# A change to a kernel

A Trainium2 kernel in raw Bass. Each change is traced through the code before it is run; then its result is given, and at the end why.

## The inputs

From the reference program:

~~~python
D_MODEL = 1024
BATCH = 1
SEQ = 512
DEPTH = 2
HEAD_DIM = 64
FOX_HEADS = (3 * D_MODEL) // (8 * HEAD_DIM)
FOX_WIDTH = FOX_HEADS * HEAD_DIM
DIFF_QK_DIM = 32
DIFF_V_DIM = 2 * DIFF_QK_DIM
DIFF_HEADS = D_MODEL // (4 * DIFF_V_DIM)
DIFF_WIDTH = DIFF_HEADS * DIFF_V_DIM
SGU_HEAD_DIM = 64
SGU_WIDTH = D_MODEL - FOX_WIDTH - DIFF_WIDTH
SGU_HEADS = SGU_WIDTH // SGU_HEAD_DIM
CHUNK = 128
Q_BLOCK = 128
IN_COLS = 3 * FOX_WIDTH + FOX_HEADS + 3 * DIFF_WIDTH + 2 * SGU_WIDTH
D_FF = 2816
ALPHA = (2 * DEPTH) ** 0.25
BETA = (8 * DEPTH) ** -0.25
LN_EPS = 1e-5
NEG_INF = -1e30
kernel_name = 'hybrid_fox_diff_sgu_macaron_deepnorm'
_drawn_inputs = setup_inputs
def setup_inputs(seed: int = 0) -> dict:
    key = jax.random.key(seed)
    ks = jax.random.split(key, 32)
    L, D, F = DEPTH, D_MODEL, D_FF
    def nrm(k, shape, scale):
        return jax.random.normal(k, shape, jnp.float32) * scale
    def gain(k, shape):
        return 1.0 + nrm(k, shape, 0.02)
    return {
        'x': nrm(ks[0], (BATCH, SEQ, D), 1.0),
        'ffn_a_w_gate': nrm(ks[1], (L, D, F), D ** -0.5),
        'ffn_a_w_up': nrm(ks[2], (L, D, F), D ** -0.5),
        'ffn_a_w_down': nrm(ks[3], (L, F, D), BETA * F ** -0.5),
        'norm_a_g': gain(ks[4], (L, D)),
        'norm_a_b': nrm(ks[5], (L, D), 0.02),
        'w_in': nrm(ks[6], (L, D, IN_COLS), D ** -0.5),
        'fox_f_bias': jax.random.uniform(ks[7], (L, FOX_HEADS), jnp.float32, 1.0, 4.0),
        'diff_lambda_q1': nrm(ks[8], (L, DIFF_QK_DIM), 0.1),
        'diff_lambda_k1': nrm(ks[9], (L, DIFF_QK_DIM), 0.1),
        'diff_lambda_q2': nrm(ks[10], (L, DIFF_QK_DIM), 0.1),
        'diff_lambda_k2': nrm(ks[11], (L, DIFF_QK_DIM), 0.1),
        'diff_norm_g': gain(ks[12], (L, DIFF_WIDTH)),
        'sgu_norm_g': gain(ks[13], (L, SGU_WIDTH)),
        'sgu_norm_b': nrm(ks[14], (L, SGU_WIDTH), 0.02),
        'sgu_w_s': nrm(ks[15], (L, SGU_HEADS, CHUNK, CHUNK), CHUNK ** -0.5),
        'sgu_b_s': 1.0 + nrm(ks[16], (L, SGU_HEADS, CHUNK), 0.1),
        'w_out': nrm(ks[17], (L, D, D), BETA * D ** -0.5),
        'norm_m_g': gain(ks[18], (L, D)),
        'norm_m_b': nrm(ks[19], (L, D), 0.02),
        'ffn_b_w_gate': nrm(ks[20], (L, D, F), D ** -0.5),
        'ffn_b_w_up': nrm(ks[21], (L, D, F), D ** -0.5),
        'ffn_b_w_down': nrm(ks[22], (L, F, D), BETA * F ** -0.5),
        'norm_b_g': gain(ks[23], (L, D)),
        'norm_b_b': nrm(ks[24], (L, D), 0.02),
    }
def setup_inputs(seed=0):
    import zlib
    import numpy as np
    out = dict(_drawn_inputs(seed))
    spreads = {}
    factors = {'diff_lambda_q1': 2.923,
     'diff_lambda_k1': 7.174,
     'diff_lambda_q2': 3.924,
     'diff_lambda_k2': 3.282,
     'diff_norm_g': 22.378,
     'sgu_norm_g': 32.903,
     'sgu_norm_b': 33.629,
     'sgu_b_s': 2.892}
    for name, (base, spread) in spreads.items():
        noise = np.random.default_rng([zlib.crc32(name.encode()), seed]).standard_normal(out[name].shape)
        drawn = base * np.exp(spread * noise) if base else spread * noise
        out[name] = __import__('jax').numpy.asarray(drawn.astype(out[name].dtype))
    for name, factor in factors.items():
        out[name] = (out[name] * factor).astype(out[name].dtype)
    return out
~~~

## The kernel

This version passes the check below. Parts that the changes do not touch are left out, as marked.

~~~python
from contextlib import ExitStack
import math
import numpy as np
import concourse.bass as bass
from concourse import mybir
ALU = mybir.AluOpType
ACT = mybir.ActivationFunctionType
F32 = mybir.dt.float32
F32R = mybir.dt.float32r
BF16 = mybir.dt.bfloat16
AX = mybir.AxisListType
P = 128
L = 2
D = 1024
S = 512
F = 2816
NT = S // P
NC = D // P
NPAIR = F // P // 2
HD = 64
FOX_H, DIFF_H, SGU_H = 6, 4, 6
FOX_W, DIFF_W, SGU_W = FOX_H * HD, DIFF_H * HD, SGU_H * HD
FOX_P, DIFF_P = FOX_H // 2, DIFF_H // 2
# ... lines 24 to 31 left out
NAT_COLS = [C_Z, C_Z + 256, C_Z + 512, C_FV, C_FV + 256, C_DV]
NPROJ = len(NAT_COLS) // 2
F_AT = C_FF - NAT_COLS[4]
SLOT = 2 * D
BODIES = FOX_P + DIFF_P
A_FFN, A_NAT, A_QK, A_WO, A_FFN2, A_ALL = (int(x) for x in np.cumsum([0, NPAIR, NPROJ, BODIES, 1, NPAIR]))
B_FFN, B_NAT, B_WO, B_FFN2, B_ALL = (int(x) for x in np.cumsum([0, NPAIR, NPROJ, 2, NPAIR]))
# ... lines 39 to 41 left out
Y_WO, Y_FFN2, Y_ALL = NPAIR, NPAIR + 1, 2 * NPAIR + 1
# ... lines 43 to 47 left out
HALF = S // 2
HALF_BANKS = [(2, 3, 4, 5), (6, 7, 4, 5)]
def build(nc, x_in, a_w, b_w, d_w, gb_row, gb_col, mix_row, mix_col, ws_in, lamv, out):
    ctx = ExitStack()
    with ctx:
        def sb(name, shape, dt=F32):
            return ctx.enter_context(nc.sbuf_tensor(name, shape, dt))
        def sem(name):
            return ctx.enter_context(nc.semaphore(name))
        bank = [ctx.enter_context(nc.psum_tensor(f"bank{i}", [P, 512], F32)) for i in range(8)]
        raw = {s: sb(f"raw{s}", [P, SLOT]) for s in "ABD"}
        whi = {s: sb(f"whi{s}", [P, SLOT], F32R) for s in "ABD"}
        wlo = {s: sb(f"wlo{s}", [P, SLOT], F32R) for s in "ABD"}
        xhi = sb("xhi", [P, NC, S], F32R)
        xlo = sb("xlo", [P, NC, S], F32R)
        res = sb("res", [P, NT, D])
        nat = sb("nat", [P, NT, D])
        s32 = sb("s32", [P, 4, 512])
        hl = sb("hl", [P, 9, 512], F32R)
# ... lines 67 to 70 left out
        mixc = sb("mixc", [P, SGU_H])
# ... lines 72 to 81 left out
        half = sb("half", [P, 4 * DIFF_H])
# ... lines 83 to 117 left out
        hi_ok = {s: sem(f"hi_ok_{s}") for s in "ABD"}
        lo_ok = {s: sem(f"lo_ok_{s}") for s in "ABD"}
# ... lines 120 to 135 left out
        x32_ok = sem("x32_ok")
        xhi_ok = sem("xhi_ok")
        x_ok = sem("x_ok")
# ... lines 139 to 151 left out
        nat_free = {s: sem(f"nat_free_{s}") for s in "AB"}
# ... lines 153 to 171 left out
        glo_ok = sem("glo_ok")
        sgu_done = sem("sgu_done")
        sgu_out = sem("sgu_out")
        q_done = sem("q_done")
        qhi_ok = sem("qhi_ok")
        khi_ok = sem("khi_ok")
        qk_ok = sem("qk_ok")
        qw_hi_ok = sem("qw_hi_ok")
        qw_ok = sem("qw_ok")
# ... lines 181 to 219 left out
        x32 = [s32[:, c // 2, (c % 2) * HALF:(c % 2) * HALF + HALF] for c in range(NC)]
# ... lines 221 to 232 left out
        Y_DIFF, Y_SGU = FOX_W, FOX_W + DIFF_W
        block = ctx.enter_context(nc.Block())
        @block.sync
        def _(sp):
            w_in_dram = {"A": a_w, "B": b_w, "D": d_w}
            def fill(s, n):
                if isinstance(n, int) and n == 0:
                    sp.dma_start(raw[s][:, :], w_in_dram[s][0, :, :]).then_inc(landed[s], 16)
                    return
                sp.wait_ge(lo_ok[s], n)
                sp.dma_start(raw[s][:, :], w_in_dram[s][bass.ds(n, 1), :, :].rearrange("a p n -> (a p) n")).then_inc(landed[s], 16)
            def norm_params(q):
                sp.dma_start(gbc[:, :, :], gb_col[bass.ds(q, 1), :, :, :].rearrange("a p g c -> (a p) g c")).then_inc(gbc_landed, 16)
                sp.dma_start(gbr[:, :, :], gb_row[bass.ds(q, 1), :, :].broadcast_to([P, 2, D])).then_inc(gbr_landed, 16)
            def ffn(l, f):
# ... lines 248 to 255 left out
                sp.wait_ge(x32_ok, (q + 1) * 2 * NC)
                sp.wait_ge(res_ok, q + 1)
                norm_params(q + 1)
            sp.dma_start(nat[:, 0:2, :], x_in[:, 0:2, :]).then_inc(x_landed, 16)
# ... lines 260 to 263 left out
            with sp.Fori(0, L) as l:
# ... lines 265 to 268 left out
                sp.dma_start(mixc[:, :], mix_col[bass.ds(l, 1), :, :].rearrange("a p n -> (a p) n")).then_inc(mix_landed, 16)
# ... lines 270 to 272 left out
                sp.wait_ge(x_ok, (3 * l + 2) * 2 * NC)
# ... lines 274 to 278 left out
                sp.wait_ge(x32_ok, (3 * l + 2) * 2 * NC)
# ... lines 280 to 288 left out
            for n, t in enumerate((1, 2, 3, 0)):
# ... lines 290 to 293 left out
                sp.dma_start(out[:, t, :], nat[:, t, :]).then_inc(out_done, 16)
            sp.wait_ge(out_done, 16 * NT)
        @block.gpsimd
        def _(pool):
# ... lines 298 to 345 left out
            def scale_gain(q):
                pool.wait_ge(gbr_landed, 16 * q + 16)
                for w in range(2):
                    g.tensor_tensor(gbr[:, w, :], gbr[:, w, :], alpha[:, :].broadcast_to([P, D]), ALU.mult).then_inc(rs_step, 1)
            def residual(l, j):
# ... lines 351 to 355 left out
                for t in range(NT):
                    g.tensor_tensor(res[:, t, :], nat[:, t, :], gbr[:, 0, :], ALU.mult).then_inc(rs_step, 1)
                for t in range(NT):
                    pool.wait_ge(rs_step, s0 + 3 + t)
                    ins = g.tensor_tensor(res[:, t, :], res[:, t, :], gbr[:, 1, :], ALU.add)
                    ins.then_inc(*((rs_step, 1) if t < NT - 1 else (res_ok, 1)))
                g.memset(idle[:, 2:3], 0.0).then_inc(rs_step, 1)
            def root(v, out_, in_, step, k, ready, n_):
                g.tensor_tensor(v, in_, eps[:, :].broadcast_to([P, n_]), ALU.add).then_inc(step, 1)
                pool.wait_ge(step, k)
                g.tensor_tensor(out_, v, half[:, 0:n_], ALU.pow).then_inc(ready, 1)
            def norm(l, j):
                q = 3 * l + j
                for h in range(NT):
                    t = slice(h, h + 1)
# ... lines 371 to 373 left out
                    g.tensor_tensor(nmr0[:, t], mv[:, t, 0], rstd[:, t], ALU.mult).then_inc(nmr_step, 1)
                    pool.wait_ge(nmr_step, NT * q + h + 1)
                    g.tensor_tensor(nmr[:, t], nmr0[:, t], mone[:, :], ALU.mult).then_inc(nmr_ok, 1)
            pool.wait_ge(x_landed, 16)
            wait_here()
            with pool.Fori(0, L) as l:
# ... lines 380 to 382 left out
                norm(l, 0)
                residual(l, 1)
                pool.wait_ge(ws_landed, 16 * l + 16)
                wait_here()
                g.affine_select(out=wsr, in_=wsr, compare_op=ALU.is_ge, fill=0.0, base=0,
# ... lines 388 to 393 stand in the diff
                    root(dve_[:, c], drs[:, c], dms[:, c], dve_ok, l * DIFF_P + p + 1, drs_ok, STEPS)
                scale_gain(3 * l + 2)
                norm(l, 1)
                residual(l, 2)
                norm(l, 2)
            pool.wait_ge(gbr_landed, 16 * 3 * L + 16)
            pool.wait_ge(za_ok, 3 * 3 * L + 1)
            g.tensor_tensor(nat[:, 0, :], nat[:, 0, :], gbr[:, 0, :], ALU.mult).then_inc(fin_pool, 1)
            pool.wait_ge(fin_pool, 1)
            g.tensor_tensor(nat[:, 0, :], nat[:, 0, :], gbr[:, 1, :], ALU.add).then_inc(fin_pool, 1)
        @block.scalar
        def _(act):
            a = nc.scalar
            def split(s, n):
                act.wait_ge(landed[s], n * 16 + 16)
                a.activation(whi[s][:, :], raw[s][:, :], ACT.Copy).then_inc(hi_ok[s], 1)
            def split_half(n, h, step):
                if h == 0:
                    act.wait_ge(landed["A"], n * 16 + 16)
                t = slice(h * D, h * D + D)
                a.activation(whi["A"][:, t], raw["A"][:, t], ACT.Copy).then_inc(step, 1)
            def turn_z(q, b_fill):
                act.wait_ge(gbc_landed, 16 * q + 16)
                for h in range(2):
                    for c in range(NC):
                        act.wait_ge(turned, q * NC + h * NT + c // 2 + 1)
                        if h == 1:
                            act.wait_ge(x_ok, q * 2 * NC + c + 1)
                        b = bank[HALF_BANKS[h][c // 2]]
                        a.activation(x32[c], b[:, (c % 2) * HALF:(c % 2) * HALF + HALF], ACT.Identity, bias=gbc[:, 1, c:c + 1],
                                     scale=gbc[:, 0, c:c + 1]).then_inc(x32_ok, 1)
                    if h == 0:
                        act.wait_ge(x2_landed, 16)
                        normalise(q, (2,))
                        split("B", b_fill)
# ... lines 429 to 433 left out
            def ffn(l, f):
                turn_z(3 * l + 2 * f, l * B_ALL + f * B_FFN2)
                def pair(i, last):
# ... lines 437 to 441 left out
                    a.activation(silu["A"], bank[0][:, :], ACT.Silu).then_inc(silu_ok["A"], 1)
# ... lines 443 to 464 left out
            with act.Fori(0, L) as l:
                ffn(l, 0)
                turn_z(3 * l + 1, l * B_ALL + B_NAT)
                for j in range(NPROJ):
                    for s in "AB":
                        k = 2 * j + (s == "B")
                        if s == "A":
                            act.wait_ge(used["A"], l * AU_ALL + A_NAT + j + 1)
                        else:
                            act.wait_ge(used["B"], l * BU_ALL + B_NAT + j + 1)
# ... lines 475 to 480 left out
                        for t in range(NT):
                            src = bank[t + (4 if s == "B" else 0)]
                            if k == 0:
                                a.activation(nat[:, t, Y_SGU:Y_SGU + 256], src[:, 0:256], ACT.Gelu_apprx_tanh).then_inc(nat_free[s], 1)
                            elif k == 1:
                                a.activation(nat[:, t, Y_SGU + 256:Y_SGU + SGU_W], src[:, 0:128], ACT.Gelu_apprx_tanh)
                                a.activation(nat[:, t, 0:128], src[:, 128:256], ACT.Gelu_apprx_tanh).then_inc(nat_free[s], 1)
                            elif k == 2:
                                a.activation(nat[:, t, 128:SGU_W], src[:, 0:256], ACT.Gelu_apprx_tanh).then_inc(nat_free[s], 1)
# ... lines 490 to 498 left out
                        if k == 4:
# ... lines 500 to 504 left out
                            a.activation(ghi, nat[:, :, 0:SGU_W], ACT.Copy).then_inc(ghi_ok, 1)
                act.wait_ge(cum_done, l + 1)
                a.activation(brow[0:FOX_H, :], bank[0][0:FOX_H, :], ACT.Copy).then_inc(chi_ok, 1)
                split("B", l * B_ALL + B_WO)
                act.wait_ge(y_done, (l * Y_ALL + Y_WO) * 8)
                split("D", l * D_ALL + D_WO)
                def query(body, b):
                    act.wait_ge(q_done, body + 1)
                    a.activation(qhi, bank[6][:, :], ACT.Copy, scale=qscale[:, bass.ds(b, 1)]).then_inc(qhi_ok, 1)
                def key(b):
                    act.wait_ge(used["A"], l * AU_ALL + A_QK + b + 1)
                    a.activation(khi, bank[7][:, :], ACT.Copy).then_inc(khi_ok, 1)
                def heads(b, d, carry, last):
# ... lines 518 to 530 left out
                    def p_hi(k):
# ... lines 532 to 535 left out
                        a.activation(pthi[k % 2][:, 0:w], bank[4 + k % 2][:, 0:w], ACT.Copy).then_inc(pthi_ok, 1)
# ... lines 537 to 562 left out
                def y_hi(i):
                    act.wait_ge(yt_done, l * NC + i + 1)
                    c = ([e[0] for e in EARLY] + LATE)[i]
                    b = 6 + i % 2 if i < len(EARLY) else i - len(EARLY)
                    a.activation(xhi[:, c, :], bank[b][:, :], ACT.Copy).then_inc(ythi_ok, 1)
# ... lines 568 to 580 left out
                split("A", l * A_ALL + A_FFN2)
# ... lines 582 to 584 left out
        def _(pe):
# ... lines 586 to 594 left out
            def w(s, lo, n):
                return whi[s][:, lo:lo + n], wlo[s][:, lo:lo + n]
            def x(c, lo=0, n=S):
                return xhi[:, c, lo:lo + n], xlo[:, c, lo:lo + n]
            def turn_z(q, h, y):
                for t in range(2):
# ... lines 601 to 606 left out
                    for i in range(NT):
                        b = HALF_BANKS[h][i]
                        if t == 0 and (b >= 6 or h == 0 and b >= 4):
                            pe.wait_ge(y_free, y * 8 + b - 3)
                        elif t == 0 and h == 1:
                            pe.wait_ge(x32_ok, q * 2 * NC + 2 * i + 2)
                        for c in (2 * i, 2 * i + 1):
                            lo = (c % 2) * HALF + t * P
# ... lines 615 to 624 stand in the diff
                        pe.wait_ge(x_ok, q * 2 * NC + h * NC + c + 1)
                        ins = chunk(h, c)
                ins.then_inc(used["A"], 1)
            def outputs(y, parts):
                def part(o, n):
                    stat, slot, off, _ = parts[n]
                    t, hf = divmod(o, 2)
                    if n == 0:
                        pe.wait_ge(y_free, y * 8 + o + 1)
                    ins = product(bank[4 + o % 4][:, :], [(stat(t), w(slot, off + hf * 512, 512))],
                                  start=(n == 0), stop=(n == 1))
                    if n == 1:
# ... lines 637 to 644 stand in the diff
                    part(o, 0)
                    part(o, 1)
            def ffn(l, f):
                def gate_up(s, i, halved=False):
                    n = l * A_ALL + f * A_FFN2 + i if s == "A" else l * B_ALL + f * B_FFN2 + i
                    it = l * 2 * NPAIR + f * NPAIR + i
                    b = 0 if s == "A" else 2
                    def chunk(h, c):
                        lo, n_ = (0, S) if h is None else (h * HALF, HALF)
                        for g in range(2):
# ... lines 655 to 665 stand in the diff
                def down(i):
                    it = l * 2 * NPAIR + f * NPAIR + i
                    pe.wait_ge(lo_ok["D"], l * D_ALL + f * D_FFN2 + i + 1)
                    waits = {"A": lambda r: pe.wait_ge(h_ok["A"], it + 1) if r == 0 else None,
                             "B": lambda r: pe.wait_ge(h_ok["B"], it * 2 + r + 1)}
                    outputs(l * Y_ALL + f * Y_FFN2 + i,
                            [(lambda t, s=s: (hhi[s][:, t * P:t * P + P], hlo[s][:, t * P:t * P + P]), "D", k * D, waits[s])
                             for k, s in enumerate("AB")])
                gate_up("A", 0, True)
                with pe.Fori(0, NPAIR - 1) as i:
# ... lines 676 to 678 left out
                gate_up("B", NPAIR - 1)
                down(NPAIR - 1)
            def project(l, b):
                n = l * A_ALL + A_QK + b
                for g in range(2):
                    if g == 0 and not (isinstance(b, int) and b == 0):
                        pe.wait_ge(qw_ok, l * BODIES + b)
                    else:
                        pe.wait_ge(lo_ok["A"], n + 1)
                    k = 0
                    for c in range(NC):
                        (shi, slo), (mhi, mlo) = w("A", (g * NC + c) * P, P), x(c)
                        for a_, b_ in ((shi, mhi), (shi, mlo), (slo, mhi)):
                            k += 1
                            ins = t_.matmul(bank[6 + g][:, :], a_, b_, start=(k == 1), stop=(k == 3 * NC))
                            if k == 3 * NC:
                                ins.then_inc(*((used["A"], 1) if g else (q_done, 1)))
                            yield
            def turn_y(l, i):
                early = i < len(EARLY)
                c = EARLY[i][0] if early else LATE[i - len(EARLY)]
                if early and i >= 2:
                    pe.wait_ge(yt_ok, l * NC + i - 1)
                b = 6 + i % 2 if early else i - len(EARLY)
                for t in range(NT):
                    ins = t_.transpose(bank[b][:, t * P:t * P + P], nat[:, t, c * P:c * P + P], ident[:, :])
                ins.then_inc(yt_done, 1)
            def early_output(l, u, parts):
                t, hf = divmod(u, 2)
                for n in parts:
# ... lines 709 to 711 left out
                    ins = product(bank[6 + u % 2][:, :], [(x(c, t * P, P), w(s, off + hf * 512, 512))],
# ... lines 713 to 715 left out
            def early(l):
# ... lines 717 to 719 left out
                pe.wait_ge(yt_ok, l * NC + len(EARLY))
                pe.wait_ge(lo_ok["A"], l * A_ALL + A_WO + 1)
                pe.wait_ge(lo_ok["B"], l * B_ALL + B_WO + 1)
                pe.wait_ge(lo_ok["D"], l * D_ALL + D_WO + 1)
# ... lines 724 to 727 left out
            def heads(l, b, d, carry, last):
                body = l * BODIES + b
                K = body * STEPS
                maps = 1 if d is None else 2
                KD = None if d is None else (l * DIFF_P + d) * STEPS
                rows = HD // maps
                def scores(k):
                    hh, t = divmod(k, NT)
# ... lines 736 to 741 stand in the diff
                        product(bank[i][:, 0:n_], [((qhi[r:r + rows, t * P:t * P + P], qlo[r:r + rows, t * P:t * P + P]),
                                                    (khi[r:r + rows, 0:n_], klo[r:r + rows, 0:n_]))], stop=False)
                        t_.matmul(bank[i][:, 0:n_], sel[0:65, hh, :], brow[0:65, 0:n_], start=False, stop=False)
                        t_.matmul(bank[i][:, t * P:n_], identb[:, :], maskb[:, :], start=False, stop=True).then_inc(s_done[m], 1)
                def turn_p(k):
# ... lines 747 to 751 left out
                    if k >= 2 or carry:
# ... lines 753 to 755 left out
                    for e in range(t + 1):
                        ins = t_.transpose(bank[4 + k % 2][:, e * P:e * P + P], s32[:, 2 * (k % 2), e * P:e * P + P], ident[:, :])
                    ins.then_inc(pt_done, 1)
                def values(k):
                    hh, t = divmod(k % STEPS, NT)
                    pe.wait_ge(pt_ok, K + k + 1)
                    vc = (b - 1 if k < 0 else b) * 2 * HD + hh * HD
                    both = bank[4 + k % 2][:, 0:2 * HD].rearrange("p (a n) -> p a n", a=2)
                    for e in range(t + 1):
                        t_.matmul(both, pthi[k % 2][:, e * P:e * P + P], vals[:, e, :, bass.ds(vc, HD)],
                                  start=(e == 0), stop=(e == t), skip_group_check=True)
                        ins = t_.matmul(both[:, 0, :], ptlo[k % 2][:, e * P:e * P + P], vhi[:, e, bass.ds(vc, HD)],
                                        start=False, stop=(e == t), skip_group_check=True)
                    ins.then_inc(pv_done, 1)
                between = early(l) if last else project(l, b + 1)
                def fill(i):
                    for _ in range(1 if last else FILL[i]):
                        next(between, None)
                for k in range(STEPS):
                    if k == 0:
                        if carry:
# ... lines 777 to 784 left out
                    if k == STEPS - 1 and not last:
# ... lines 786 to 793 left out
                    if k >= 2 or carry:
                        values(k - 2)
                if last:
# ... lines 797 to 802 left out
            t_.transpose(bank[0][:, 0:P], ident[:, :], ident[:, :])
            with pe.Fori(0, L) as l:
                ffn(l, 0)
                def natural(s, j, halved=False):
                    def chunk(h, c):
                        for t in range(NT) if h is None else (2 * h, 2 * h + 1):
# ... lines 809 to 819 stand in the diff
                natural("A", 0, True)
                with pe.Fori(0, NPROJ - 1) as j:
                    natural("B", j)
                    natural("A", j + 1)
                natural("B", NPROJ - 1)
                pe.wait_ge(nat_free["A"], l * NT * NPROJ + NT * NPROJ)
                pe.wait_ge(lf_ok, l + 1)
                for b in range(NT):
# ... lines 828 to 833 stand in the diff
                    o = bank[1 + h // 2][:, (h % 2) * 256:(h % 2) * 256 + 256].rearrange("p (c n) -> p c n", c=NT)
                    ins = product(o, [((wshi[:, h * P:h * P + P], wslo[:, h * P:h * P + P]),
# ... lines 836 to 846 stand in the diff
                    heads(l, p + 1, None, True, False)
                for d in range(DIFF_P):
                    heads(l, FOX_P + d, d, True, d == DIFF_P - 1)
                for u in (6, 7):
                    early_output(l, u, range(2))
                t_.transpose(bank[2][:, 0:P], ident[:, :], ident[:, :]).then_inc(wo_b_done, 1)
# ... lines 853 to 857 left out
                pe.wait_ge(lo_ok["B"], l * B_ALL + B_WO + 2)
                pe.wait_ge(o_ok, (l + 1) * BODIES * STEPS)
                pe.wait_ge(wo_free, l * 8 + 8)
                outputs(l * Y_ALL + Y_WO,
                        [(lambda t, c=c: x(c, t * P, P), "B", k * D,
                          lambda r, k=k: pe.wait_ge(yt_ok, l * NC + len(EARLY) + k + 1) if r == 0 else None)
                         for k, c in enumerate(LATE)])
                ffn(l, 1)
        @block.vector
        def _(dve):
            v = nc.vector
            def f32(ap):
                return ap.bitcast(F32)
# ... lines 871 to 891 stand in the diff
                            last = NT - 1
                            v.tensor_scalar(nat[:, last, :], res[:, last, :], mv[:, last, 0:1], rstd[:, last:last + 1],
                                            ALU.subtract, ALU.mult).then_inc(zd_ok, 1)
                    if h == 0:
                        split("B", b_fill)
            def accumulate(o, b, scale, step):
                t, hf = divmod(o, 2)
                r = res[:, t, hf * 512:hf * 512 + 512]
                v.scalar_tensor_tensor(out=r, in0=bank[b][:, :], scalar=scale, in1=r,
                                       op0=ALU.mult, op1=ALU.add).then_inc(step, 1)
            def add(y, o, scale):
                dve.wait_ge(y_done, y * 8 + o + 1)
                accumulate(o, 4 + o % 4, scale, y_free)
            def add_outputs(y, scale):
                dve.wait_ge(y_free, y * 8 + 4)
                for o in range(8):
                    add(y, o, scale)
            def last_outputs(l, j, y, scale):
                q = 3 * l + j
                dve.wait_ge(y_free, y * 8 + 4)
                for half in range(2):
                    for i in range(5):
                        if i < 4:
# ... lines 915 to 920 stand in the diff
                            if hf == 1:
                                dve.wait_ge(st_ok, q * 8 + o + 1)
# ... lines 923 to 929 stand in the diff
                    dve.wait_ge(silu_ok["A"], it + 1)
                    dve.wait_ge(hhi_ok["A"], it)
                    v.tensor_tensor(h32["A"], silu["A"], bank[1][:, :], ALU.mult).then_inc(h32_ok["A"], 1)
                    split("A", l * A_ALL + f * A_FFN2 + i + 1)
                    dve.wait_ge(hhi_ok["A"], it + 1)
                    v.tensor_tensor(hlo["A"], h32["A"], f32(hhi["A"]), ALU.subtract).then_inc(h_ok["A"], 1)
                    for h in range(2):
                        t = slice(h * 256, h * 256 + 256)
                        dve.wait_ge(silu_ok["B"], it * 2 + h + 1)
                        v.tensor_tensor(h32["B"][:, t], silu["B"][:, t], bank[3][:, t], ALU.mult).then_inc(h32_ok["B"], 1)
                    for h in range(2):
                        t = slice(h * 256, h * 256 + 256)
                        dve.wait_ge(hhi_ok["B"], it * 2 + h + 1)
                        v.tensor_tensor(hlo["B"][:, t], h32["B"][:, t], f32(hhi["B"][:, t]), ALU.subtract).then_inc(h_ok["B"], 1)
                with dve.Fori(0, NPAIR - 1) as i:
                    pair(i)
                    dve.wait_ge(res_ok, 3 * l + 2 * f + 1)
                    add_outputs(l * Y_ALL + f * Y_FFN2 + i, 0.5)
                    split("B", l * B_ALL + f * B_FFN2 + i + 1)
                pair(NPAIR - 1)
                last_outputs(l, 2 * f, l * Y_ALL + f * Y_FFN2 + NPAIR - 1, 0.5)
# ... lines 951 to 958 left out
            v.tensor_tensor(lamp[:, :, :, 0, :], lamp[:, :, :, 0, :], lamp[:, :, :, 1, :], ALU.mult).then_inc(lam_step, 1)
            dve.wait_ge(lam_step, 1)
            v.tensor_reduce(lams[:, :, :], lamp[:, :, :, 0, :], AX.X, ALU.add).then_inc(lam_step, 1)
            dve.wait_ge(lame_ok, 1)
            v.tensor_tensor(nlam[:, :], lame[:, :, 1], lame[:, :, 0], ALU.subtract).then_inc(lam_step, 1)
            dve.wait_ge(lam_step, 3)
            dve.wait_ge(const_ok, CONSTS)
            v.tensor_tensor(nlam[:, :], nlam[:, :], ilam[:, :], ALU.subtract).then_inc(lam_step, 1)
            dve.wait_ge(pos_ok, 1)
            v.tensor_copy(brow[64:65, :], s32[64:65, 0, :]).then_inc(pos_ok, 1)
# ... lines 969 to 975 stand in the diff
                split("A", l * A_ALL + A_NAT + 1)
                split("B", l * B_ALL + B_NAT + 1)
                split("A", l * A_ALL + A_NAT + 2)
                dve.wait_ge(nat_free["B"], l * NT * NPROJ + NT)
                dve.wait_ge(nat_free["A"], l * NT * NPROJ + 2 * NT)
                for t in range(NT):
                    v.bn_stats(gst[:, t, :], nat[:, t, 0:SGU_W]).then_inc(gst_ok, 1)
# ... lines 983 to 987 left out
                v.tensor_tensor(wslo, wsr, f32(wshi), ALU.subtract).then_inc(wslo_ok, 1)
                def values(k):
                    s = "AB"[k % 2]
                    lo, n = ((0, 256), (256, FOX_W - 256), (FOX_W, DIFF_W))[k - 3]
                    for t in range(NT):
                        src = bank[t + (4 if s == "B" else 0)]
                        dve.wait_ge(vhi_ok, l * 3 * NT + (k - 3) * NT + t + 1)
                        if k == 4:
                            v.tensor_tensor(flog[:, t, :], src[:, F_AT:F_AT + FOX_H], f_bias, ALU.add).then_inc(f_ok, 1)
                        v.tensor_tensor(vlo[:, t, lo:lo + n], src[:, 0:n], f32(vhi[:, t, lo:lo + n]),
                                        ALU.subtract).then_inc(nat_free[s], 1)
                values(3)
                split("B", l * B_ALL + B_NAT + 2)
                dve.wait_ge(grs_ok, l + 1)
                for t in range(NT):
                    v.tensor_scalar(nat[:, t, 0:SGU_W], nat[:, t, 0:SGU_W], gmv[:, t, 0:1], grs[:, t:t + 1],
                                    ALU.subtract, ALU.mult).then_inc(gn_ok, 1)
                for t in range(NT):
                    dve.wait_ge(gn_ok, l * NT + t + 1)
                    v.tensor_tensor(nat[:, t, 0:SGU_W], nat[:, t, 0:SGU_W], sgu_g, ALU.mult).then_inc(gg_ok, 1)
                for t in range(NT):
                    dve.wait_ge(gg_ok, l * NT + t + 1)
                    v.tensor_tensor(nat[:, t, 0:SGU_W], nat[:, t, 0:SGU_W], sgu_b, ALU.add).then_inc(gb_ok, 1)
                values(4)
                dve.wait_ge(f_ok, l * NT + NT)
                v.scalar_tensor_tensor(out=fneg[:, :, :], in0=flog[:, :, :], scalar=-1.0, in1=flog[:, :, :],
                                       op0=ALU.mult, op1=ALU.min).then_inc(fneg_ok, 1)
                split("A", l * A_ALL + A_QK)
                dve.wait_ge(fln_ok, l + 1)
                v.scalar_tensor_tensor(out=lf[:, :, :], in0=flog[:, :, :], scalar=0.0, in1=fln[:, :, :],
                                       op0=ALU.min, op1=ALU.subtract).then_inc(lf_ok, 1)
                dve.wait_ge(ghi_ok, l + 1)
                v.tensor_tensor(glo, nat[:, :, 0:SGU_W], f32(ghi), ALU.subtract).then_inc(glo_ok, 1)
                values(5)
# ... lines 1022 to 1034 stand in the diff
                    v.tensor_copy(sel[0:65, :, :], selall[0:65, bass.ds(b * 2, 2)].broadcast_to([65, 2, P])).then_inc(qk_ok, 1)
                    dve.wait_ge(qhi_ok, body + 1)
                    v.scalar_tensor_tensor(out=qlo, in0=bank[6][:, :], scalar=qscale[:, bass.ds(b, 1)], in1=f32(qhi),
                                           op0=ALU.mult, op1=ALU.subtract).then_inc(qk_ok, 1)
                def key(body):
                    dve.wait_ge(khi_ok, body + 1)
                    v.tensor_tensor(klo, bank[7][:, :], f32(khi), ALU.subtract).then_inc(qk_ok, 1)
                def y_lo(i):
                    dve.wait_ge(ythi_ok, l * NC + i + 1)
                    c = ([e[0] for e in EARLY] + LATE)[i]
                    b = 6 + i % 2 if i < len(EARLY) else i - len(EARLY)
                    v.tensor_tensor(xlo[:, c, :], bank[b][:, :], f32(xhi[:, c, :]), ALU.subtract).then_inc(yt_ok, 1)
# ... lines 1047 to 1049 left out
                def rms(p, stage):
                    pair = l * DIFF_P + p
                    lo = Y_DIFF + p * 2 * HD
                    yd = nat[:, :, lo:lo + 2 * HD]
                    if stage == 0:
                        dve.wait_ge(o_ok, (l * BODIES + FOX_P + p + 1) * STEPS)
                        v.scalar_tensor_tensor(out=sq[:, :, :], in0=yd, scalar=1.0 / HD, in1=yd, op0=ALU.mult,
                                               op1=ALU.mult).then_inc(sq_ok, 1)
                    elif stage == 1:
                        dve.wait_ge(sq_ok, pair + 1)
                        v.tensor_reduce(dms[:, p * STEPS:p * STEPS + STEPS], sq[:, :, :].rearrange("p t (h n) -> p (t h) n", n=HD),
                                        AX.X, ALU.add).then_inc(dms_ok, 1)
                    elif stage == 2:
                        dve.wait_ge(drs_ok, pair + 1)
                        for t in range(NT):
                            yt = yd[:, t, :].rearrange("p (h n) -> p h n", n=HD)
                            i = p * STEPS + 2 * t
                            v.tensor_tensor(yt, yt, drs[:, i:i + 2].broadcast_to([P, 2, HD]), ALU.mult).then_inc(dn_ok, 1)
# ... lines 1068 to 1074 left out
                def heads(b, d, carry, last):
# ... lines 1076 to 1091 left out
                    def mix(k):
# ... lines 1093 to 1097 left out
                        v.scalar_tensor_tensor(out=wlam[:, k:k + 1], in0=rinv[:, k, 1:2], scalar=rsum[:, i:i + 1],
                                               in1=nlam1[:, :], op0=ALU.mult, op1=ALU.mult).then_inc(wlam_ok, 1)
                        dve.wait_ge(wlam_ok, KD + k + 1)
                        w_ = (k % NT + 1) * P
                        v.scalar_tensor_tensor(out=s32[:, i, 0:w_], in0=s32[:, i + 1, 0:w_], scalar=wlam[:, k:k + 1],
                                               in1=s32[:, i, 0:w_], op0=ALU.mult, op1=ALU.add).then_inc(mixp_ok, 1)
                    def p_lo(k):
                        w_ = (k % NT + 1) * P
                        dve.wait_ge(pthi_ok, K + k + 1)
                        v.tensor_tensor(ptlo[k % 2][:, 0:w_], bank[4 + k % 2][:, 0:w_], f32(pthi[k % 2][:, 0:w_]),
                                        ALU.subtract).then_inc(pt_ok, 1)
                    def output(k):
# ... lines 1110 to 1112 left out
                        o = nat[:, t, bass.ds((b - 1 if k < 0 else b) * 2 * HD + hh * HD, HD)]
                        dve.wait_ge(rinv_ok, K + k + 1)
                        b_ = bank[4 + k % 2]
                        v.tensor_scalar(olo[:, k % 2, :], b_[:, HD:2 * HD], rinv[:, j, 0:1], None, ALU.mult).then_inc(olo_ok, 1)
                        dve.wait_ge(olo_ok, K + k + 1)
                        v.scalar_tensor_tensor(out=o, in0=b_[:, 0:HD], scalar=rinv[:, j, 0:1], in1=olo[:, k % 2, :],
                                               op0=ALU.mult, op1=ALU.add).then_inc(o_ok, 1)
                    for k in range(STEPS):
                        if k == 0 and carry:
# ... lines 1122 to 1126 left out
                        if k == STEPS - 1 and not last:
# ... lines 1128 to 1136 left out
                        if last and k < len(EARLY) // 2:
# ... lines 1138 to 1140 left out
                        elif k >= 1:
                            inverse(k - 1)
                        if k >= 1:
                            p_lo(k - 1)
                        if last and k < len(EARLY) // 2:
# ... lines 1146 to 1155 stand in the diff
                            dve.wait_ge(res_ok, 3 * l + 2)
                        if last and k >= 4:
                            early_add(k - 4)
                    if last:
                        output(STEPS - 2)
                        p_lo(STEPS - 1)
                        early_add(4)
# ... lines 1163 to 1169 stand in the diff
                with dve.Fori(0, FOX_P - 1) as p:
                    heads(p + 1, None, True, False)
                for d in range(DIFF_P):
                    heads(FOX_P + d, d, True, d == DIFF_P - 1)
                rms(DIFF_P - 1, 0)
# ... lines 1175 to 1178 left out
                split("B", l * B_ALL + B_WO + 1)
# ... lines 1180 to 1183 left out
                split("A", l * A_ALL + A_FFN2)
                dve.wait_ge(wo_free, l * 8 + 8)
                last_outputs(l, 1, l * Y_ALL + Y_WO, 1.0)
                ffn(l, 1)
            dve.wait_ge(gbr_landed, 16 * 3 * L + 16)
            for n, t in enumerate((1, 2, 3)):
# ... lines 1190 to 1192 left out
                v.scalar_tensor_tensor(out=nat[:, t, :], in0=res[:, t, :], scalar=mv[:, t, 0:1], in1=gbr[:, 0, :],
                                       op0=ALU.subtract, op1=ALU.mult).then_inc(fin_step, 1)
                dve.wait_ge(fin_step, n + 1)
                v.scalar_tensor_tensor(out=nat[:, t, :], in0=nat[:, t, :], scalar=rstd[:, t:t + 1], in1=gbr[:, 1, :],
                                       op0=ALU.mult, op1=ALU.add).then_inc(fin_ok, 1)
CONSTS = 10 + 2 * L + BODIES + 1 + 2 + 2 + DIFF_H
def lay_out(i):
    def cols(w, n, width):
        return w.reshape(NC, P, n, width).transpose(2, 1, 0, 3)
    def ffn(l, k):
        g, u = (cols(i[f"ffn_{k}_w_{x}"][l], 2 * NPAIR, P) for x in ("gate", "up"))
# ... lines 1204 to 1206 left out
    A, B, Dn = [], [], []
# ... lines 1208 to 1220 left out
    A, B, Dn = np.concatenate(A + [A[0][0:1]]), np.concatenate(B), np.concatenate(Dn)
# ... lines 1222 to 1250 left out
~~~

## The check

Each version is built for the chip and then run in the instruction-level simulator with its race detector on. The run must end, and the outputs must be finite and agree with the reference within bounds. A version can fail by a data race, a semaphore race, a deadlock, NaN or inf, wrong values, a read of memory that it has not written, or a refusal by the build. The simulator fills memory that was never written with NaN and refuses most reads of bytes that still belong to an earlier tile.

## Change 1, to the kernel above

~~~diff
--- before.py
+++ after.py
@@ -388,6 +388,12 @@
                                 pattern=[[0, SGU_H], [1, P]], channel_multiplier=-1).then_inc(ws_tri, 1)
                 pool.wait_ge(gmv_ok, NT * l + NT)
                 root(gve[:, :], grs[:, :], gmv[:, :, 1], gve_ok, l + 1, grs_ok, NT)
+                with pool.Fori(0, BODIES) as b:
+                    for h, (ready, done_) in enumerate(((qw_hi_ok, qw_ok), (hi_ok["A"], lo_ok["A"]))):
+                        pool.wait_ge(ready, (l * BODIES if h == 0 else l * A_ALL + A_QK + 1) + b + 1)
+                        c = slice(h * D, h * D + D)
+                        g.tensor_tensor(wlo["A"][:, c], raw["A"][:, c], whi["A"][:, c].bitcast(F32),
+                                        ALU.subtract).then_inc(done_, 1)
                 for p in range(DIFF_P):
                     c = slice(p * STEPS, p * STEPS + STEPS)
                     pool.wait_ge(dms_ok, l * DIFF_P + p + 1)
@@ -615,10 +621,11 @@
                             ins = t_.transpose(bank[b][:, lo:lo + P], nat[:, 2 * h + t, c * P:c * P + P], ident[:, :])
                         if t == 1:
                             ins.then_inc(turned, 1)
-            def first(q, y, chunk):
+            def first(q, y, n, chunk):
                 for h in range(2):
                     if h == 0:
                         turn_z(q, 0, y)
+                        pe.wait_ge(lo_ok["A"], n + 1)
                     for c in range(NC):
                         if h == 0 and c == NC - 2:
                             turn_z(q, 1, y)
@@ -637,8 +644,11 @@
                         ins.then_inc(y_done, 1)
                 for n in range(2):
                     parts[n][3](0)
-                    for o in range(4):
-                        part(o, n)
+                    part(0, n)
+                    part(1, n)
+                for o in (2, 3):
+                    part(o, 0)
+                    part(o, 1)
                 for n in range(2):
                     parts[n][3](1)
                 for o in range(4, 8):
@@ -655,11 +665,11 @@
                             ins = product(bank[b + g][:, lo:lo + n_], [(w(s, (g * NC + c) * P, P), x(c, lo, n_))],
                                           start=(c == 0), stop=(c == NC - 1))
                         return ins
-                    pe.wait_ge(lo_ok[s], n + 1)
                     pe.wait_ge(h32_ok[s], it if s == "A" else it * 2)
                     if halved:
-                        first(3 * l + 2 * f, l * Y_ALL + f * Y_FFN2, chunk)
+                        first(3 * l + 2 * f, l * Y_ALL + f * Y_FFN2, n, chunk)
                     else:
+                        pe.wait_ge(lo_ok[s], n + 1)
                         for c in range(NC):
                             ins = chunk(None, c)
                         ins.then_inc(used[s], 1)
@@ -736,6 +746,8 @@
                     n_ = (t + 1) * P
                     for m in range(maps):
                         i = 2 * (k % 2) + m
+                        if k == 1 and not carry:
+                            pe.wait_ge(sgu_out, l * SGU_H + SGU_H)
                         if k >= 2 or (carry and (m == 0 or d > 0)):
                             pe.wait_ge(exp_ok[m], (K if m == 0 else KD) + k - 1)
                         r = hh * HD + m * rows
@@ -809,11 +821,12 @@
                             ins = product(bank[t + (4 if s == "B" else 0)][:, 0:256], [(x(c, t * P, P), w(s, c * 256, 256))],
                                           start=(c == 0), stop=(c == NC - 1))
                         return ins
-                    pe.wait_ge(lo_ok[s], (l * A_ALL + A_NAT if s == "A" else l * B_ALL + B_NAT) + j + 1)
+                    n = (l * A_ALL + A_NAT if s == "A" else l * B_ALL + B_NAT) + j
                     pe.wait_ge(nat_free[s], l * NT * NPROJ + j * NT)
                     if halved:
-                        first(3 * l + 1, l * Y_ALL + NPAIR, chunk)
+                        first(3 * l + 1, l * Y_ALL + NPAIR, n, chunk)
                     else:
+                        pe.wait_ge(lo_ok[s], n + 1)
                         for c in range(NC):
                             ins = chunk(None, c)
                         ins.then_inc(used[s], 1)
@@ -828,6 +841,9 @@
                     ins = t_.matmul(bank[0][0:FOX_H, :], lf[:, b, :], since[:, (3 - b) * P:(3 - b) * P + S],
                                     start=(b == 0), stop=(b == NT - 1))
                 ins.then_inc(cum_done, 1)
+                pe.wait_ge(nat_free["B"], l * NT * NPROJ + NT * NPROJ)
+                for _ in project(l, 0):
+                    pass
                 pe.wait_ge(wslo_ok, l + 1)
                 pe.wait_ge(glo_ok, l + 1)
                 for h in range(SGU_H):
@@ -836,11 +852,7 @@
                                        (ghi[:, :, h * HD:h * HD + HD], glo[:, :, h * HD:h * HD + HD]))])
                     if h % 2:
                         ins.then_inc(sgu_done, 1)
-                pe.wait_ge(nat_free["B"], l * NT * NPROJ + NT * NPROJ)
-                for _ in project(l, 0):
-                    pass
                 pe.wait_ge(const_ok, CONSTS)
-                pe.wait_ge(sgu_out, l * SGU_H + SGU_H)
                 pe.wait_ge(c_ok, l + 1)
                 heads(l, 0, None, False, False)
                 with pe.Fori(0, FOX_P - 1) as p:
@@ -871,21 +883,19 @@
             def split(s, n):
                 dve.wait_ge(hi_ok[s], n + 1)
                 v.tensor_tensor(wlo[s][:, :], raw[s][:, :], f32(whi[s][:, :]), ALU.subtract).then_inc(lo_ok[s], 1)
-            def split_half(n, h, ready, step):
-                dve.wait_ge(*ready)
-                t = slice(h * D, h * D + D)
-                v.tensor_tensor(wlo["A"][:, t], raw["A"][:, t], f32(whi["A"][:, t]), ALU.subtract).then_inc(step, 1)
-            def turn(q, b_fill):
+            def half_chunk(q, h, c):
+                n = q * 2 * NC + h * NC + c
+                t = slice(h * HALF, h * HALF + HALF)
+                if c < NC:
+                    dve.wait_ge(x32_ok, n + 1)
+                    v.tensor_copy(xhi[:, c, t], x32[c]).then_inc(xhi_ok, 1)
+                if c >= 1:
+                    dve.wait_ge(xhi_ok, n)
+                    v.tensor_tensor(xlo[:, c - 1, t], x32[c - 1], f32(xhi[:, c - 1, t]), ALU.subtract).then_inc(x_ok, 1)
+            def turn(q, b_fill, begun):
                 for h in range(2):
-                    for c in range(NC + 1):
-                        n = q * 2 * NC + h * NC + c
-                        t = slice(h * HALF, h * HALF + HALF)
-                        if c < NC:
-                            dve.wait_ge(x32_ok, n + 1)
-                            v.tensor_copy(xhi[:, c, t], x32[c]).then_inc(xhi_ok, 1)
-                        if c >= 1:
-                            dve.wait_ge(xhi_ok, n)
-                            v.tensor_tensor(xlo[:, c - 1, t], x32[c - 1], f32(xhi[:, c - 1, t]), ALU.subtract).then_inc(x_ok, 1)
+                    for c in range(begun if h == 0 else 0, NC + 1):
+                        half_chunk(q, h, c)
                         if h == 0 and c == 4:
                             dve.wait_ge(rstd_ok, NT * q + NT)
                             dve.wait_ge(x2_landed, 16)
@@ -915,6 +925,8 @@
                             add(y, 4 * half + i, scale)
                         if i >= 1:
                             o = 4 * half + i - 1
+                            if half == 1 and i >= 3 and j < 2:
+                                half_chunk(q + 1, 0, i - 3)
                             t, hf = divmod(o, 2)
                             dve.wait_ge(y_free, y * 8 + 4 + o + 1)
                             v.bn_stats(st[:, t, hf, :], res[:, t, hf * 512:hf * 512 + 512]).then_inc(st_ok, 1)
@@ -923,7 +935,7 @@
                                 wait_here(6 + t)
                                 v.bn_aggr(mv[:, t, :], st[:, t, :, :].rearrange("p a n -> p (a n)")).then_inc(mv_ok, 1)
             def ffn(l, f):
-                turn(3 * l + 2 * f, l * B_ALL + f * B_FFN2)
+                turn(3 * l + 2 * f, l * B_ALL + f * B_FFN2, 2 * f)
                 def pair(i):
                     it = l * 2 * NPAIR + f * NPAIR + i
                     split("D", l * D_ALL + f * D_FFN2 + i)
@@ -969,7 +981,7 @@
             dve.wait_ge(lam_step, 4)
             with dve.Fori(0, L) as l:
                 ffn(l, 0)
-                turn(3 * l + 1, l * B_ALL + B_NAT)
+                turn(3 * l + 1, l * B_ALL + B_NAT, 2)
                 dve.wait_ge(mix_landed, l * 32 + 32)
                 v.tensor_copy(nlam1[:, :], nlam[:, bass.ds(l, 1)]).then_inc(nlam1_ok, 1)
                 v.tensor_scalar(diff_g, diff_g, olam[:, bass.ds(l, 1)], None, ALU.mult).then_inc(dgs_ok, 1)
@@ -1022,13 +1034,6 @@
                 dve.wait_ge(chi_ok, l + 1)
                 v.tensor_tensor(brow[32:32 + FOX_H, :], bank[0][0:FOX_H, :], f32(brow[0:FOX_H, :]),
                                 ALU.subtract).then_inc(c_ok, 1)
-                for h in range(SGU_H):
-                    if h % 2 == 0:
-                        dve.wait_ge(sgu_done, l * (SGU_H // 2) + h // 2 + 1)
-                    o = bank[1 + h // 2][:, (h % 2) * 256:(h % 2) * 256 + 256].rearrange("p (c n) -> p c n", c=NT)
-                    u = nat[:, :, Y_SGU + h * HD:Y_SGU + h * HD + HD]
-                    v.scalar_tensor_tensor(out=u, in0=o, scalar=mixc[:, h:h + 1], in1=u, op0=ALU.add,
-                                           op1=ALU.mult).then_inc(sgu_out, 1)
                 split("B", l * B_ALL + B_WO)
                 split("D", l * D_ALL + D_WO)
                 def query(body, b):
@@ -1146,10 +1151,6 @@
                             y_lo(2 * k + 1)
                         if k >= 2 or (carry and k == 1):
                             output(k - 2)
-                        if k == 1:
-                            split_half(l * A_ALL + A_QK + b + 1, 1, (hi_ok["A"], l * A_ALL + A_QK + b + 2), lo_ok["A"])
-                        if k == 5 and not last:
-                            split_half(l * A_ALL + A_QK + b + 2, 0, (qw_hi_ok, l * BODIES + b + 2), qw_ok)
                         if last and 2 <= k <= 5:
                             rms(0, k - 2)
                         if last and k == 3:
@@ -1163,7 +1164,13 @@
                         output(STEPS - 1)
                 query(l * BODIES, 0)
                 key(l * BODIES)
-                split_half(l * A_ALL + A_QK + 1, 0, (qw_hi_ok, l * BODIES + 1), qw_ok)
+                for h in range(SGU_H):
+                    if h % 2 == 0:
+                        dve.wait_ge(sgu_done, l * (SGU_H // 2) + h // 2 + 1)
+                    o = bank[1 + h // 2][:, (h % 2) * 256:(h % 2) * 256 + 256].rearrange("p (c n) -> p c n", c=NT)
+                    u = nat[:, :, Y_SGU + h * HD:Y_SGU + h * HD + HD]
+                    v.scalar_tensor_tensor(out=u, in0=o, scalar=mixc[:, h:h + 1], in1=u, op0=ALU.add,
+                                           op1=ALU.mult).then_inc(sgu_out, 1)
                 dve.wait_ge(nlam1_ok, l + 1)
                 wait_here(5)
                 heads(0, None, False, False)
~~~

### Trace

1. Hunks in order.
   - Pool: a new `Fori(0, BODIES)` writes `wlo["A"]` halves and increments `qw_ok` and `lo_ok["A"]`.
   - PE `first`: the `lo_ok["A"]` wait moves behind `turn_z(q, 0, y)`.
   - `outputs`: the order of parts for o = 0..3 changes (banks 4..7).
   - `gate_up` and `natural`: the wait moves accordingly.
   - `scores`: a `sgu_out` wait is added at k = 1 of the first body.
   - PE: `project(l, 0)` (banks 6, 7) moves ahead of the SGU products (banks 1..3), and the old `sgu_out` wait goes.
   - DVE: `half_chunk` is factored out, `turn` gains `begun`, and `last_outputs` runs two chunks early.
   - DVE: the SGU block moves behind `query` and `key`, and the `split_half` calls go.

2. Pool loop counts, with BODIES = 5. Trip b = 0 waits `qw_hi_ok` >= 5l+1 and `hi_ok["A"]` >= l*A_ALL+A_QK+2. Trip 2 waits 5l+3 and A_QK+4. Trip 4 waits 5l+5 and A_QK+6, which is A_WO+1. The removed DVE calls used the same numbers: `l * BODIES + 1` for the first and b+2 up to 5 for h = 0, and `A_QK + b + 2` for h = 1. PE's `project(l, b)` waits `qw_ok` >= 5l+b, which is Pool trip b-1. The counts agree.

3. Can two engines' increments of `lo_ok["A"]` meet one wait? DVE's `split("A", l * A_ALL + A_QK)` gives A_QK+1. Pool's first increment needs fill A_QK+1, which sync issues only after `sp.wait_ge(lo_ok[s], n)` with n = A_QK+1. DVE's next increment, for fill A_FFN2, needs a fill that waits for all five Pool increments. The increments form a chain and do not race.

4. Does Pool's loop block the later `root(dve_...)`? `rms(0, 2)` in the last body at k = 4 waits `drs_ok`. Pool must first finish trip 4, whose second half DVE formerly took at k = 1 of that body, so ScalarE delivered it without needing `drs_ok`. No cycle shows. The operands are all in SBUF and within [P, 1024], which Pool may access. Sync's reuse of `raw["A"]` follows the h = 1 increment. By the Trainium skill's GPSIMD page each core takes its share of N before N+1 and completion needs all eight, so h = 0 is finished too.

5. The moved `lo_ok` wait: does `turn_z` at h = 0 lose protection on banks 2 and 3, which have no wait of their own? After an FFN, `down(NPAIR - 1)` waits `h_ok["B"]` up to it*2+2. DVE produces that after `silu["B"] * bank[3]`, and SiLU has read bank 2 before it. After the mixer, PE waits `o_ok` for all bodies. Weights are still guarded by `pe.wait_ge(lo_ok["A"], n + 1)` before any chunk. That place holds.

6. `outputs`: o = 0, 1 run with n = 0, then `parts[1][3](0)`, then n = 1; afterwards o = 2, 3 run with both parts. Each bank still gets start then stop. The r = 0 wait covers t = 0, 1, hence o = 0..3. `y_done` rises in o order 1, 2, 3, 4. Sound.

7. Early chunks: in half 1, i = 3 calls chunk 0 and i = 4 calls chunk 1, for j = 0 and 1. Callers then use `begun` 2 for `turn(3l+1)` and `2 * f` = 2 for f = 1; with f = 0 it is 0, matching `j < 2`. Does chunk 0 deadlock on `x32_ok`? It needs tokens 0 and 1, whose `bn_aggr` ran in half 0. PE's bank 4 and 5 waits are y'*8+1 and y'*8+2, met by the adds of o = 4 and 5, while DVE has already added o = 7. Overwriting `xhi` is behind `y_done` of o = 7, after every PE read. The waits in lines 601 to 606 are left out, but no token 2 or 3 value is visibly needed.

8. PSUM after the moved SGU: the first body has maps = 1, so k = 0 writes bank 0 and k = 1 writes bank 2. SGU results lie in banks 1, 2, 3. Bank 0 is guarded by `c_ok`, bank 2 by the new `sgu_out` wait, and banks 1 and 3 are first written by diff bodies, later still. PSUM is covered.

9. What about the SBUF operands of SGU? Formerly the SGU products were issued before `project(l, 0)`. MATMULs complete in program order, so `q_done` told ScalarE that the reads of `ghi`, `glo`, `wshi` and `wslo` were over. Now `act.wait_ge(q_done, body + 1)` passes before those products, and `a.activation(qhi, bank[6]...)`, `khi`, `qlo` and `klo` are written with nothing ordering them after SGU. DVE's `query(l * BODIES, 0)` and `key` also precede its `sgu_done` waits. That is harmless only if the buffers are disjoint.

10. Are they? The views are defined in lines 181 to 219 and 221 to 232, left out. The printed sizes speak: `hl` is [P, 9, 512], 4608 elements. `ghi` and `glo` are NT*384 = 1536 each; `wshi` and `wslo` are 6*128 = 768 each; the sum is 4608, exactly `hl`. q and k, hi and lo, are four slots of 512. `raw`/`whi`/`wlo` 72 KiB, `xhi`/`xlo` 32, `res`/`nat` 32, `s32` 8, `hl` 18, hi and lo values about 20 and `gbr` 8 make 190 KiB before masks, parameters and `since`, against about 208 usable. Another 8 KiB for q and k alone is hardly there, and `s32` holds the probabilities. So q and k very probably share `hl`; six slots of `ghi` and `glo` plus four exceed nine, so any placement of both in it overlaps.

11. Follow it for l = 0: PE finishes `project(l, 0)`, `q_done` becomes 1, and ScalarE writes `qhi` while PE reads the SGU operands. No semaphore orders the pair, so the race detector would report it before wrong values are compared. The removed ordering has no replacement in the diff: the new `sgu_out` wait protects PE's bank 2 only.

12. Weighing: the Pool splits, early chunks, reordered parts and PSUM banks close on printed lines. The open place is the q/k write beside the SGU reads, which rests on an aliasing inferred from sizes. The forecast is a data race there, with a pass if the left-out views keep q and k apart.

Verdict before the run: it fails with a data race (chance of passing: 38 in 100).

### Result

The version failed with a data race.

~~~text
RaceCondition: Single-core race (core 0)
READ(hl) without proper synchronization with prior op WRITE(hl) which is Activation instruction #179, but this READ is only synchronized with Activation instructions through #175.
Prior Instruction I-1262 : ACT Activation wait:S[q_done]>=R[Activation_tmp_1259] out=[dt.float32r@hl_set:[[4608, 128], [1, 512]]] in=[dt.float32@bank6_set:[[512, 128], [1, 512]], 0, dt.float32@qscale_set:[[5, 128], [1, 1]], 0] func=ActivationFunctionType.Copy  update:S[qhi_ok]++1
Current Instruction I-3203 :  PE Matmult wait:S[glo_ok]>=R[PE_tmp_3141] out=[dt.float32@bank1_set:[[512, 128], [1, 256]]] in=[dt.float32r@hl_set:[[4608, 128], [384, 4], [1, 64]], dt.float32r@hl_set+3072:[[4608, 128], [1, 128]]] start_tensor_calc=True stop_tensor_calc=False tile_size=(128, 128) tile_position=(0, 0) 
~~~

## Trying a fix

Steps 9 to 11 found it: I-1262, behind `q_done`, is the `qhi` copy; I-3203, behind `glo_ok`, is the first SGU product, reading `ghi` at 0 and +3072 of `hl`. ScalarE must wait for all three `sgu_done` increments before `qhi` and `khi`, which keeps `project(l, 0)` early.

~~~diff
--- before.py
+++ after.py
@@ -517,6 +517,8 @@
                 def query(body, b):
                     act.wait_ge(q_done, body + 1)
+                    act.wait_ge(sgu_done, (l + 1) * (SGU_H // 2))
                     a.activation(qhi, bank[6][:, :], ACT.Copy, scale=qscale[:, bass.ds(b, 1)]).then_inc(qhi_ok, 1)
                 def key(b):
+                    act.wait_ge(sgu_done, (l + 1) * (SGU_H // 2))
                     act.wait_ge(used["A"], l * AU_ALL + A_QK + b + 1)
                     a.activation(khi, bank[7][:, :], ACT.Copy).then_inc(khi_ok, 1)
~~~

Three increments per layer match `SGU_H // 2`. `qlo` and `klo` follow `qhi_ok` and `khi_ok`, so they inherit the order. No cycle shows: `ghi_ok` and `glo_ok` precede both query calls in their engines' order, and PE needs nothing of `query` before the SGU products. The next layer's increments follow its `ghi`, hence these waits. Left-out lines may hide a second fault in the Pool loop or the early chunks, but a pass is favoured. Chance of passing: 82 in 100.

The patched version passed the check.

The pass confirms that the missing order was ScalarE's; the patched version was not run on a chip. It cures the fault and keeps `project(l, 0)` early, and both copies now follow the SGU products. For `qhi` the overlap given up was the fault itself; the place of `khi` is not printed, so its order after the SGU products may be more than is needed. "reading `ghi` at 0 and +3072" is wrong: +3072 is `wshi`. The wait in `key` is likely redundant behind `query`; neither wait was tested alone.

## Why change 1 failed

Engines are ordered only by semaphores, as the Trainium skill's overview page states, and two views of one buffer are one piece of memory where they overlap. Before the change `q_done` followed the SGU matmuls, and its TensorE page states that MATMULs complete in program order, so it also released their operands. A chip could be harmed: whenever ScalarE's write lands before PE's read, PE multiplies q values in place of `ghi`; that is not run.

The trace in hindsight. The forecast was right. Step 9 decided it, by asking what the old order had protected besides PSUM, and step 11 follows the pair that the message names. One detail of step 11 is wrong: `q_done` does not wait for PE to finish `project(l, 0)`. It rises after the g = 0 pass, while the 24 matmuls of g = 1 are still to come, so ScalarE is released even earlier. The conclusion stands. Step 10 recounts correctly: 1536 + 1536 + 768 + 768 = 4608, and six slots plus four exceed nine. Its claim that q and k share `hl` rested on left-out views and a space guess; the message settles it for `qhi` at offset 0 and puts `wshi` at 3072. The places of `qlo`, `khi` and `klo` stay unprinted. Steps 5 and 7 leaned partly on left-out lines. The patched version keeps every hunk of the change, the early `project(l, 0)` included, so the check has no complaint about the Pool loop, the early chunks, the reordered parts or the PSUM banks.

To carry over. When work is moved ahead of other work on the same engine, check whether its completion semaphore also served to release memory that the overtaken work reads or writes. Where the views over a shared buffer such as `hl` are not shown, adding up their sizes can show that they must overlap.
